# A change to a kernel

A Trainium2 kernel in raw Bass. Each change is traced through the code before it is run; then its result is given, and at the end why.

## The inputs

From the reference program:

~~~python
D_MODEL = 1024
BATCH = 1
SEQ = 1024
DEPTH = 2
DEC_BATCH = 1
DEC_SEQ = 32
PAST_LEN = 256
CHUNK = 64
QBLOCK = 128
HEAD_DIM = 64
N_RET = 6
N_FOX = 6
N_DIFF = 6
DIFF_QK = HEAD_DIM // 2
RET_W = N_RET * HEAD_DIM
FOX_W = N_FOX * HEAD_DIM
DIFF_W = N_DIFF * HEAD_DIM
MIX_W = RET_W + FOX_W + DIFF_W
IN_W = 4 * RET_W + 3 * FOX_W + N_FOX + 3 * DIFF_W
D_FF = 4 * D_MODEL
ROPE_THETA = 10000.0
EPS = 1e-6
FORGET_BIAS = 3.0
kernel_name = 'hybrid_streaming_encoder_step'
_drawn_inputs = setup_inputs
def setup_inputs(seed: int = 0) -> dict:
    key = jax.random.key(seed)
    ks = jax.random.split(key, 32)
    f32 = jnp.float32
    def nrm(k, shape, scale):
        return jax.random.normal(k, shape, f32) * scale
    return {
        'x_prompt': nrm(ks[0], (BATCH, SEQ, D_MODEL), 1.0),
        'x_sample': nrm(ks[1], (DEC_BATCH, DEC_SEQ, D_MODEL), 1.0),
        'cache_fox_k': nrm(ks[2], (DEPTH, DEC_BATCH, PAST_LEN, N_FOX, HEAD_DIM), 1.0),
        'cache_fox_v': nrm(ks[3], (DEPTH, DEC_BATCH, PAST_LEN, N_FOX, HEAD_DIM), 1.0),
        'cache_fox_logf': jax.nn.log_sigmoid(nrm(ks[4], (DEPTH, DEC_BATCH, PAST_LEN, N_FOX), 1.0) + FORGET_BIAS),
        'cache_diff_k': nrm(ks[5], (DEPTH, DEC_BATCH, PAST_LEN, N_DIFF, HEAD_DIM), 1.0),
        'cache_diff_v': nrm(ks[6], (DEPTH, DEC_BATCH, PAST_LEN, N_DIFF, HEAD_DIM), 1.0),
        'state_ret': nrm(ks[7], (DEPTH, DEC_BATCH, N_RET, HEAD_DIM, HEAD_DIM), 0.5),
        'c_prompt': nrm(ks[8], (BATCH, D_MODEL), 1.0),
        'c_sample': nrm(ks[9], (DEC_BATCH, D_MODEL), 1.0),
        'norm1_g': 1.0 + nrm(ks[10], (DEPTH, D_MODEL), 0.05),
        'norm2_g': 1.0 + nrm(ks[11], (DEPTH, D_MODEL), 0.05),
        'w_ada': nrm(ks[12], (DEPTH, D_MODEL, 6 * D_MODEL), D_MODEL ** -0.5),
        'b_ada': nrm(ks[13], (DEPTH, 6 * D_MODEL), 0.02),
        'w_in': nrm(ks[14], (DEPTH, D_MODEL, IN_W), D_MODEL ** -0.5),
        'b_forget': FORGET_BIAS + nrm(ks[15], (DEPTH, N_FOX), 0.1),
        'ret_norm_g': 1.0 + nrm(ks[16], (DEPTH, RET_W), 0.05),
        'ret_norm_b': nrm(ks[17], (DEPTH, RET_W), 0.02),
        'lam_q1': nrm(ks[18], (DEPTH, DIFF_QK), 0.1),
        'lam_k1': nrm(ks[19], (DEPTH, DIFF_QK), 0.1),
        'lam_q2': nrm(ks[20], (DEPTH, DIFF_QK), 0.1),
        'lam_k2': nrm(ks[21], (DEPTH, DIFF_QK), 0.1),
        'diff_norm_g': 1.0 + nrm(ks[22], (DEPTH, DIFF_W), 0.05),
        'w_out': nrm(ks[23], (DEPTH, MIX_W, D_MODEL), MIX_W ** -0.5),
        'w_up': nrm(ks[24], (DEPTH, D_MODEL, D_FF), D_MODEL ** -0.5),
        'w_down': nrm(ks[25], (DEPTH, D_FF, D_MODEL), D_FF ** -0.5),
        'final_g': 1.0 + nrm(ks[26], (D_MODEL,), 0.05),
    }
def setup_inputs(seed=0):
    import zlib
    import numpy as np
    out = dict(_drawn_inputs(seed))
    spreads = {}
    factors = {'cache_fox_logf': 12.008,
     'ret_norm_g': 3.54,
     'ret_norm_b': 8.0,
     'lam_q1': 3.147,
     'lam_q2': 2.898,
     'lam_k2': 5.83,
     'diff_norm_g': 2.706}
    for name, (base, spread) in spreads.items():
        noise = np.random.default_rng([zlib.crc32(name.encode()), seed]).standard_normal(out[name].shape)
        drawn = base * np.exp(spread * noise) if base else spread * noise
        out[name] = __import__('jax').numpy.asarray(drawn.astype(out[name].dtype))
    for name, factor in factors.items():
        out[name] = (out[name] * factor).astype(out[name].dtype)
    return out
~~~

## The kernel

This version passes the check below. Parts that the changes do not touch are left out, as marked.

~~~python
import numpy as np
import concourse.bass as bass
import concourse.mybir as mybir
D, FF, L = 1024, 4096, 2
TP, TS, PAST, CHUNK = 1024, 32, 256, 64
T = TP + TS
KB = D // 128
HD, PAIRS = 64, 3
GW = 352
GROUPS = T // GW
QT = 9
NKEY = T + PAST
# ... lines 13 to 16 left out
PAIR_BASE = [0, 16, 29]
OUT_BASE = [12, 25, 38]
# ... lines 19 to 21 left out
EPS = 1e-6
# ... lines 23 to 25 left out
def rows(t):
    return 128 if t < 8 else TS
# ... lines 28 to 32 left out
def key_products():
    out = []
    for qb in range(2):
        for kt in range(4 * qb + 4):
            q0 = max(128 * kt, 512 * qb)
            out.append((qb, q0, 512 * (qb + 1) - q0, 128 * kt, 128, kt, kt >= 4 * qb, kt == 0, kt == 4 * qb + 3))
    out += [(2, TP, TS, TP, TS, 8, True, True, False), (2, TP, TS, T, 128, 9, False, False, False),
            (2, TP, TS, T + 128, 128, 10, False, False, True)]
    return out
PRODUCTS = key_products()
# ... lines 43 to 50 stand in the diff
    def mark(self, ins):
        ins.then_inc(self.sem, 1)
        self.k += 1
        return self.k
    def link(self, ins):
        self.eng.wait_ge(self.sem, self.mark(ins))
# ... lines 57 to 64 left out
def build(nc, I, O):
    F32, F32R, BF = mybir.dt.float32, mybir.dt.float32r, mybir.dt.bfloat16
    ALU, ACT, AX = mybir.AluOpType, mybir.ActivationFunctionType, mybir.AxisListType
# ... lines 68 to 79 left out
    h_hi = sb("h_hi", [128, KB * T], F32R)
    h_lo = sb("h_lo", [128, KB * T], F32R)
# ... lines 82 to 90 left out
    head_mean = sb("head_mean", [128, 128])
# ... lines 92 to 96 left out
    consts = sb("consts", [128, 4])
# ... lines 98 to 112 left out
    nm = sb("nm", [128, 9])
    nm_hi = sb("nm_hi", [128, 9], F32R)
    nm_parts = sb("nm_parts", [128, 9, 2])
# ... lines 116 to 131 left out
    kT, e = at("kT", [128, NKEY], F32, region_b)
    qT, e = at("qT", [128, T], F32, e)
    v_tok, e = at("v_tok", [128, 11, 3, HD], F32, e)
    pT, _ = at("pT", [128, 2, 512], F32, e)
    qk_tok, e = at("qk_tok", [128, 2, 256], F32, e)
# ... lines 137 to 144 left out
    stack_k, stack_q = [None, None], [None, None]
    e = own
    for z in range(2):
        stack_k[z], e = at(f"stack_k{z}", [128, NKEY], F32R, e)
        stack_q[z], e = at(f"stack_q{z}", [128, T], F32R, e)
# ... lines 150 to 161 left out
    ps = nc.alloc_psum_tensor("ps", [128, 8, 512], F32)
# ... lines 163 to 165 left out
    passed, const_in, layer_in, act_self, dve_self, pool_hi = S("passed"), S("const_in"), S("layer_in"), S("act_self"), S("dve_self"), S("pool_hi")
# ... lines 167 to 174 left out
        S(n) for n in ("sq_ready", "sq_used", "ms_ready", "rb_ready", "tn_ready", "hi_ready", "lo_ready")]
    up_ps, up_relu, up_hi, up_lo, down_ps, down_kept, sq_kept = [
        S(n) for n in ("up_ps", "up_relu", "up_hi", "up_lo", "down_ps", "down_kept", "sq_kept")]
# ... lines 178 to 180 left out
        S(n) for n in ("f_ps", "f_exp", "f_ln", "f_z", "f_log", "f_turned", "f_tok", "f_cum", "f_rows", "f_wsplit", "f_in",
                       "f_cache", "f_out")]
    M = []
    for m in range(3):
        names = ["proj", "qk_kept", "v_kept", "turned", "qkT_kept", "o_ps", "o_kept", "stat", "rstd", "normed",
                 "mix_turned", "mix_hi_kept", "mix_lo_kept", "kv_out", "cache_k", "cache_v"]
        names += [["u_ps", "state_kept", "s_ps", "s_kept", "gate_ps", "gate_exp", "gate_kept", "y_pre", "y_gated",
                   "decay_in", "state_in", "state_out"],
# ... lines 189 to 195 stand in the diff
    CONSTS = [(ident[:], "c_ident"), (mean_of[:], "c_mean"), (ident_bf[:], "c_ident_bf"), (mask_bf[:], "c_mask"),
              (sel[:], "c_sel"), (head_mean[:], "c_head_mean"), (rope_r[:], "c_rope_r"), (rope_d[:], "c_rope_d"), (kw_t[:], "c_kw"), (qw_t[:], "c_qw"),
              (cd_t[:], "c_cd"), (consts[:], "c_consts"), (final_g[:], "final_g"), (x[:], "x"), (cond[:], "c")]
    LAYER = [(ada_bias[:], "b_ada"), (norm_g[:], "norm_g"), (vec[:], "vec"), (bias_f[:], "b_forget"), (lam_v[:], "lam"),
             (lam_c[:], "c_lam")]
    def settle(e):
        e.sem_inc(passed, 1)
    def from_layer(name, li):
        src = I[name][ds(li, 1)]
        dims = "abcdef"[:len(src.shape) - 1]
        return src.rearrange(f"o {' '.join(dims)} -> (o {dims[0]}) {' '.join(dims[1:])}")
    def pair_ap(a, n):
        src = a[ds(n, 1)]
# ... lines 209 to 214 left out
    with nc.Block() as block:
# ... lines 216 to 233 left out
        def _(pool):
            pool.sem_inc(raw_used, PRIME - 1)
            def split(li, u, uc, slot, width, used):
# ... lines 237 to 239 left out
                pool.tensor_copy(w_hi[:, slot, 0:width], raw[:, uc % 2, 0:width]).then_inc(pool_hi, 1)
                pool.wait_ge(pool_hi, 1)
                pool.sem_clear(pool_hi)
                pool.tensor_tensor(w_lo[:, slot, 0:width], raw[:, uc % 2, 0:width], w_hi[:, slot, 0:width].bitcast(F32),
# ... lines 244 to 249 stand in the diff
                for m in range(3):
                    slots += [0, 1, 2, 0][:UNITS[m]] * PAIRS + [0, 1] * (OUT_UNITS // 2)
                for u, slot in enumerate(slots):
# ... lines 253 to 258 stand in the diff
                        used_after[0] = li * NU + r * 2 + (MLP_BASE + s + 1)
                        split(li, li * (NU // 2) + r + (MLP_BASE // 2 + 1), s, s, UNIT,
                              li * NU + r * 2 + (MLP_BASE + s - 1 + 1))
        @block.tensor
        def _(pe):
            mm = nc.tensor.matmul
            turn = nc.tensor.transpose
# ... lines 266 to 302 left out
            def pairs(m, li):
# ... lines 304 to 306 left out
                with pe.Fori(0, PAIRS) as j:
                    n = li * PAIRS + j
                    ub = li * NU + j * UNITS[m] + PAIR_BASE[m]
                    def turn_qk(t):
                        r, bank = rows(t), 4 + t % 2
                        if t == 0 and m == 0:
                            pe.wait_ge(s["mix_hi_kept"], n * 3 + 1)
                            pe.wait_ge(s["mix_lo_kept"], n * 3 + 1)
# ... lines 315 to 320 stand in the diff
                        turn(ps[:, bank, 128:128 + r], qk_tok[0:r, t % 2, 128:256], ident[0:r, 0:r]).then_inc(s["turned"], 1)
                    pe.wait_ge(w_ready, ub + 3)
                    for t in range(QT):
                        if t >= 2:
                            pe.wait_ge(s["qk_kept"], n * 9 + (t - 1))
                            pe.wait_ge(s["v_kept"], n * 9 + (t - 1))
# ... lines 327 to 333 stand in the diff
                        if t:
                            turn_qk(t - 1)
# ... lines 336 to 338 left out
                    pe.wait_ge(s["qkT_kept"], n * 9 + 9)
# ... lines 340 to 352 left out
            def retention(s, n, ub):
# ... lines 354 to 371 left out
                for i in range(18):
# ... lines 373 to 381 left out
                    bank = 6 + i % 2
# ... lines 383 to 394 left out
                for g in range(GROUPS):
                    for k in range(KB):
                        for w, low in PASSES:
                            last = mm(ps[:, g, 0:GW], w[:, 0, k * 128:(k + 1) * 128],
                                      (h_lo if low else h_hi)[:, k * T + g * GW:k * T + (g + 1) * GW],
                                      start=(k == 0 and w is w_hi and not low), stop=(k == KB - 1 and low == 1))
                    last.then_inc(s["gate_ps"], 1)
# ... lines 402 to 458 stand in the diff
                def score(a, i):
# ... lines 460 to 465 stand in the diff
                    settle(pe)
                    diagonal = diagonal and not (qb == 2 and m == 2)
                    todo = operands(a, True)
                    for y, (sk, sq_, rk) in enumerate(todo):
# ... lines 470 to 475 left out
                    last.then_inc(s["st"], 1)
                def weigh(a, i):
                    qb, q0, w, k0, kr, vt, diagonal, first, end = PRODUCTS[i]
                    g, o, h = a * NP + i, 3 * a + qb, head_of(m, a)
                    if first and o >= 2:
                        pe.wait_ge(s["blocked"], n * (NC * 3) + (o - 1))
                    pe.wait_ge(s["exped"], n * (NC * NP) + (g + 1))
                    settle(pe)
# ... lines 484 to 509 stand in the diff
                c = li * 3 + m
                settle(pe)
                with pe.Fori(0, 2) as r:
                    for s in range(2):
                        pe.wait_ge(w_ready, li * NU + r * 2 + (OUT_BASE[m] + s + 1))
# ... lines 515 to 526 left out
            def forget(li):
# ... lines 528 to 544 left out
                for b in range(2):
                    for t in range(4 * b + 4):
                        c0 = max(128 * t, 512 * b)
# ... lines 548 to 614 left out
        def _(act):
# ... lines 616 to 624 left out
            act.sem_inc(M[2]["rstd_kept"], 1)
# ... lines 626 to 655 left out
            def norm(li, c, which, p):
# ... lines 657 to 659 left out
                for g in range(GROUPS):
# ... lines 661 to 665 left out
                    for k in range(KB):
                        act.wait_ge(tn_ready, c * 24 + (g * KB + k + 1))
                        for a, b, q in segments(g):
                            last = A(h_hi[:, k * T + a:k * T + b], tn[:, k % 2, a - g * GW:b - g * GW], ACT.Identity,
                                     bias=mod[:, shift + k, q:q + 1])
                        last.then_inc(hi_ready, 1)
                done()
            def pairs(m, li):
# ... lines 674 to 676 left out
                if m:
                    fixed, none = consts[:, 3:4], consts[:, 2:3]
                    for z in ((1,) if m == 1 else (0, 1)):
                        own_.mark(A(stack_k[z][96:128, :], none[96:128].to_broadcast([32, NKEY]), ACT.Identity,
                                    bias=fixed[96:128]))
                    if m == 1:
                        own_.mark(A(stack_q[1][64:96, :], none[64:96].to_broadcast([32, T]), ACT.Identity,
                                    bias=fixed[64:96]))
                    own_.restart(settle)
                settle(act)
                with act.Fori(0, PAIRS) as j:
                    n = li * PAIRS + j
                    def turned(t):
                        r, c0 = rows(t), 128 * t
# ... lines 691 to 696 stand in the diff
                        if t == 0:
                            if m:
                                act.wait_ge(s["kv_out"], n * (STORES[m] * 16) + 1)
                                act.wait_ge(s["mix_lo_kept"], n * 3 + 1)
# ... lines 701 to 704 left out
                            else:
                                act.dma_start(kT[:, T:NKEY], pair_ap(I["cache_k"][m - 1], n)).then_inc(s["cache_k"], 16)
# ... lines 707 to 713 stand in the diff
                    turned(8)
                    if m:
                        act.wait_ge(s["qkT_kept"], n * 9 + 9)
                        act.dma_start(pair_ap(O["k"][m - 1], n), kT[:, 0:T]).then_inc(s["kv_out"], 16)
                        act.wait_ge(s["v_kept"], n * 9 + 9)
                        for h in range(2):
                            act.dma_start(pair_ap(O["v_p"][m - 1], n)[:, :, 64 * h:64 * h + 64],
                                          v_tok[:, 0:8, 2 * h, :]).then_inc(s["kv_out"], 16)
                        act.dma_start(pair_ap(O["v_s"][m - 1], n).rearrange("p (h d) -> p h d", h=2),
                                      v_tok[0:TS, 8, 0:3:2, :]).then_inc(s["kv_out"], 16)
# ... lines 724 to 740 left out
                    for i, (bank, c0, w) in enumerate(((4, 0, 512), (5, 512, 512), (3, 1024, 32)) if m == 0 else ()):
                        act.wait_ge(s["mix_turned"], n * 3 + (i + 1))
                        settle(act)
                        if m == 0:
# ... lines 745 to 747 left out
                            A(mix_hi[:, ds(j * T + c0, w)], sq_r[:, c0:c0 + w], ACT.Copy).then_inc(s["mix_hi_kept"], 1)
                    own_.restart(settle)
                if m:
                    act.wait_ge(s["kv_out"], (li + 1) * (PAIRS * STORES[m] * 16) + 1)
# ... lines 752 to 793 stand in the diff
                    if g >= 2:
                        act.wait_ge(s["pv"], n * (NC * NP) + (g - 1))
                    act.wait_ge(s["st"], n * (NC * NP) + (g + 1))
                    A(pT[0:kr, g % 2, 0:w], ps[0:kr, 4 + g % 2, 0:w], ACT.Exp, bias=zero[0:kr]).then_inc(s["exped"], 1)
                def inverse(a, qb):
                    o, h = 3 * a + qb, head_of(m, a)
                    act.wait_ge(s["pv"], n * (NC * NP) + (a * NP + BLOCK_END[qb] + 1))
                    if m == 2 and a % 2:
                        dst = kT
                        if qb == 0:
                            act.wait_ge(s["kv_out"], (n + 1) * (STORES[m] * 16) + 1)
# ... lines 805 to 841 stand in the diff
                        act.wait_ge(s["blocked"], (n + 1) * (NC * 3))
                    else:
                        act.wait_ge(s["scaled"], n * 3 + (g + 1))
                    settle(act)
                    A(mix_hi[:, ds(j * T + g * GW, GW)], qT[:, g * GW:(g + 1) * GW],
                      ACT.Copy).then_inc(s["mix_hi_kept"], 1)
# ... lines 848 to 912 left out
        def _(dve):
# ... lines 914 to 922 left out
                dve.sem_inc(M[m]["mix_lo_kept"], 1)
# ... lines 924 to 984 left out
            def rotate(m, t, bank):
                half = 32 if m == 0 else 16
                r = rows(t)
                tab = rope_r if m == 0 else rope_d
                tmp = rope_tmp
                G = 256 // (2 * half)
                src = ps[0:r, bank, 0:256].rearrange("p (g s d) -> p g s d", g=G, s=2)
                dst = qk_tok[0:r, t % 2, :].rearrange("p (g s d) -> p g s d", g=G, s=2)
                both = tmp[0:r, 0:256].rearrange("p (g s d) -> p g s d", g=G, s=2)
                t2 = tmp[0:r, 256:384].rearrange("p (g d) -> p g d", g=G)
                t1 = tmp[0:r, 384:512].rearrange("p (g d) -> p g d", g=G)
                cos = tab[0:r, t, 0, :].unsqueeze(1).to_broadcast([r, G, half])
                sin = tab[0:r, t, 1, :].unsqueeze(1).to_broadcast([r, G, half])
                own_.mark(v.tensor_tensor(both[:, :, 0, :], src[:, :, 0, :], cos, ALU.mult))
                own_.mark(v.tensor_tensor(both[:, :, 1, :], src[:, :, 1, :], cos, ALU.mult))
                own_.mark(v.tensor_tensor(t2, src[:, :, 1, :], sin, ALU.mult))
                link(v.tensor_tensor(t1, src[:, :, 0, :], sin, ALU.mult))
                own_.mark(v.tensor_tensor(dst[:, :, 0, :], both[:, :, 0, :], t2, ALU.subtract))
                return v.tensor_tensor(dst[:, :, 1, :], both[:, :, 1, :], t1, ALU.add)
            def pairs(m, li):
# ... lines 1005 to 1013 left out
                with dve.Fori(0, PAIRS) as j:
# ... lines 1015 to 1017 left out
                    for t in range(QT):
                        r = rows(t)
# ... lines 1020 to 1028 stand in the diff
                            else:
                                link(last)
                                for h in range(2):
# ... lines 1032 to 1034 left out
                                last.then_inc(s["qk_kept"], 1)
# ... lines 1036 to 1042 left out
            def retention(s, n, j):
# ... lines 1044 to 1064 left out
                for i in range(18):
                    t, h = divmod(i, 2)
                    r = rows(t)
                    if i + 1 < 18:
                        decayed(i + 1)
# ... lines 1070 to 1114 stand in the diff
                    dst = (kT if m == 2 and a % 2 else qT)[64 * h:64 * h + 64, c0:c0 + w]
                    y = qT[64 * h:64 * h + 64, c0:c0 + w]
                    dve.wait_ge(s["inverse"], n * (NC * 3) + (o + 1))
                    last = v.tensor_tensor(dst, ps[64 * h:64 * h + 64, 6 + o % 2, 0:w], dst, ALU.mult)
                    if m == 2 and a % 2:
# ... lines 1120 to 1145 stand in the diff
                    dve.wait_ge(s["o_kept"], n * 18 + 18)
                    o = o_tok[:].rearrange("p t (h d) -> p (t h) d", h=2)
                    sqs = sq_r[:].rearrange("p (a d) -> p a d", d=64)
# ... lines 1149 to 1152 left out
                    v.tensor_reduce(st1[:], sqs, AX.X, ALU.add).then_inc(s["stat"], 1)
# ... lines 1154 to 1224 left out
            def mlp(li):
                begin(dve, li, 10)
                settle(dve)
                with dve.Fori(0, MLP_CHUNKS) as f:
                    n = li * MLP_CHUNKS + f
                    for b in range(FB):
                        for g in range(GROUPS):
# ... lines 1232 to 1237 left out
                            c0 = b * T + g * GW
# ... lines 1239 to 1260 left out
            for g in range(GROUPS):
                dve.wait_ge(rb_ready, 2 * L * 3 + g + 1)
                for k in range(KB):
# ... lines 1264 to 1270 stand in the diff
    def rope(half):
        inv = f(10000.0) ** (-np.arange(half, dtype=f) / f(half))
        ang = pos[:, None] * inv[None, :]
        both = np.stack([np.cos(ang), np.sin(ang)], 1).astype(f)
# ... lines 1275 to 1293 left out
    consts = np.tile(np.array([[EPS, 1.0, 0.0, 0.0]]), (128, 1))
# ... lines 1295 to 1301 left out
    t.update(c_rope_r=rope(32), c_rope_d=rope(16), c_ident_bf=np.eye(128).astype(bf), c_mask=mask.astype(bf),
             c_sel=sel.astype(bf))
# ... lines 1304 to 1351 left out
def kernel(**inputs):
# ... lines 1353 to 1356 left out
    I = {n: nc.dram_tensor(f"in_{n}", a.shape, mybir.dt.from_np(a.dtype), kind="ExternalInput").ap()
# ... lines 1358 to 1360 left out
        I[n] = [I[n + "0"], I[n + "1"]]
# ... lines 1362 to 1367 left out
    parts = []
# ... lines 1369 to 1379 left out
~~~

## The check

Each version is built for the chip and then run in the instruction-level simulator with its race detector on. The run must end, and the outputs must be finite and agree with the reference within bounds. A version can fail by a data race, a semaphore race, a deadlock, NaN or inf, wrong values, a read of memory that it has not written, or a refusal by the build. The simulator fills memory that was never written with NaN and refuses most reads of bytes that still belong to an earlier tile. The race detector takes semaphore waits and drains, with what follows from them, as order. Queue order serves between TensorE's matmuls and transposes, except in the row-tile case below; on another engine it does not order a compute instruction's write after an earlier compute instruction's read, whatever the distance. It also counts as data races, when nothing orders them, two engines on one PSUM bank and 32-partition quadrant, reads included; two matmuls from different row tiles of one tiling mode into one bank and quadrant; and two Pool instructions in which different Q7 cores both read or both write the same 16 partitions, the cores being counted from each operand's start partition. A wait on an engine's compute instruction covers its earlier compute instructions. Most reads of SBUF or PSUM bytes last written under another tensor's name are refused, padding included.

## Change 1, to the kernel above

~~~diff
--- before.py
+++ after.py
@@ -43,8 +43,18 @@
 NP = len(PRODUCTS)
 BLOCK_END = [i for i, p in enumerate(PRODUCTS) if p[8]]
 COMPONENTS = [0, 2, 4]
-STEPS = [0, 13, 11]
-STEPS_AT = {5: [0, 1], 6: [2, 3], 7: [4], 8: [5], 9: [6], 10: [7], 11: [8], 14: [9, 10]}
+ROW_STEPS = [0, 1, 2, 3, 4, "turn 0", 5, 6, 7, 8, "turn 1"]
+STEPS = [[], ["gates 0", "gates 1"] + ROW_STEPS, ROW_STEPS]
+TURNED_TILES = [range(0, 4), range(4, 9)]
+STEP_AT = [3, 4, 5, 6, 7, 8, 9, 10, 11, 12]
+STORES = [0, 4, 4]
+PROJ_BANK = [6, 0, 0]
+MS_BANK = [6, 7, 4]
+EARLY = [0, 1, 2]
+Q_CHUNKS = [(0, 384), (384, 768), (768, T)]
+K_CHUNKS = [(0, 384), (384, 768), (768, NKEY)]
+def split_count(m, a, c):
+    return c * EARLY[m] + a + 1 if a < EARLY[m] else a * 3 + c + 1
 class Chain:
     def __init__(self, eng, sem):
         self.eng, self.sem, self.k = eng, sem, 0
@@ -189,7 +199,7 @@
                   ["step", "step_used", "k_high", "q_high", "copies", "low", "parts", "st", "exped", "pv", "inverse",
                    "blocked", "framed", "sel_kept"],
                   ["step", "step_used", "k_high", "q_high", "copies", "low", "parts", "st", "exped", "pv", "inverse",
-                   "blocked", "framed", "squared", "ms", "rstd_kept", "scaled"]][m]
+                   "blocked", "framed", "at_zero", "fixed", "squared", "ms", "rstd_kept", "scaled"]][m]
         M.append({n: S(f"m{m}_{n}") for n in names})
     def head_of(m, a):
         return a if m == 1 else a // 2
@@ -244,6 +254,23 @@
                                    ALU.subtract).then_inc(w_ready, 1)
                 pool.wait_ge(w_ready, li * NU + u + 1 if isinstance(u, int) else used_after[0])
                 pool.sem_inc(raw_used, 1)
+            def repeat(n, a):
+                s = M[2]
+                for c in range(3):
+                    if c == 0:
+                        pool.wait_ge(s["qkT_kept"], n * 9 + 9)
+                        pool.wait_ge(s["cache_k"], (n + 1) * 16)
+                        pool.wait_ge(s["st"], n * (4 * NP) + (a - 1) * NP)
+                    row_k, row_q = {2: (32, 0), 3: (64, 32)}[a]
+                    (k0, k1), (q0, q1) = K_CHUNKS[c], Q_CHUNKS[c]
+                    settle(pool)
+                    pool.tensor_copy(stack_k[a % 2][row_k:row_k + 32, k0:k1],
+                                     kT[32 * a:32 * a + 32, k0:k1]).then_inc(pool_hi, 1)
+                    pool.wait_ge(pool_hi, 1)
+                    pool.sem_clear(pool_hi)
+                    pool.tensor_copy(stack_q[a % 2][row_q:row_q + 32, q0:q1],
+                                     qT[32 * a:32 * a + 32, q0:q1]).then_inc(s["copies"], 1)
+                    pool.wait_ge(s["copies"], n * 12 + split_count(2, a, c))
             used_after = [None]
             with pool.Fori(0, L) as li:
                 slots = []
@@ -253,6 +280,9 @@
                     before = [v for v in range(u) if slots[v] == slot]
                     last = before[-1] + 1 if before else 0
                     split(li, u, u, slot, UNIT, li * NU + (last + 1))
+                    if u >= PAIR_BASE[2] and u < OUT_BASE[2] and (u - PAIR_BASE[2]) % 3 == 2:
+                        for a in (2, 3):
+                            repeat(li * PAIRS + (u - PAIR_BASE[2]) // 3, a)
                 settle(pool)
                 with pool.Fori(0, 4 * MLP_CHUNKS) as r:
                     for s in range(2):
@@ -315,6 +345,8 @@
                         if t >= 2:
                             pe.wait_ge(s["qkT_kept"], n * 9 + (t - 1))
                         pe.wait_ge(s["qk_kept"], n * 9 + (t + 1))
+                        if t == 0 and m == 2:
+                            pe.wait_ge(s["rstd_kept"], n * 3 + 1)
                         if r < 128:
                             settle(pe)
                         turn(ps[:, bank, 0:r], qk_tok[0:r, t % 2, 0:128], ident[0:r, 0:r])
@@ -327,7 +359,7 @@
                         r = rows(t)
                         for k in range(KB):
                             for w, low in PASSES:
-                                last = mm(ps[0:r, 6 + t % 2, 0:384], (h_lo if low else h_hi)[:, k * T + 128 * t:k * T + 128 * t + r],
+                                last = mm(ps[0:r, PROJ_BANK[m] + t % 2, 0:384], (h_lo if low else h_hi)[:, k * T + 128 * t:k * T + 128 * t + r],
                                           w[:, :, k * 128:(k + 1) * 128],
                                           start=(k == 0 and w is w_hi and not low), stop=(k == KB - 1 and low == 1))
                         last.then_inc(s["proj"], 1)
@@ -402,57 +434,58 @@
                 pe.wait_ge(s["gate_ps"], n * 3 + 3)
                 pe.sem_inc(w_used, 1)
             def attention(m, s, n):
-                NC, NS = COMPONENTS[m], STEPS[m]
+                NC, NS = COMPONENTS[m], len(STEPS[m])
                 pe.wait_ge(s["cache_k"], (n + 1) * 16)
                 pe.wait_ge(s["cache_v"], (n + 1) * 32)
                 pe.wait_ge(s["framed"], n + 1)
                 if m == 1:
                     pe.wait_ge(s["sel_kept"], n + 1)
-                else:
-                    pe.wait_ge(s["rstd_kept"], n * 3 + 1)
+                pe.wait_ge(s["mix_lo_kept"], n * 3 + 1)
                 def operands(a, shifted):
                     if m == 1:
                         return [(stack_k[0], stack_q[0], 128), (stack_k[1], stack_q[1], 98 if shifted else 96)]
                     return [(stack_k[a % 2], stack_q[a % 2], 98 if shifted else 96)]
                 def step(a, k):
-                    base = (n * NC + a) * NS
                     pair = a * NS + k
                     bank = 2 * (pair % 2)
+                    what = STEPS[m][k]
                     if pair >= 2:
                         pe.wait_ge(s["step_used"], n * (NC * NS) + (pair - 1))
-                    if k == 0:
-                        for name in ("k_high", "q_high", "copies", "low"):
-                            pe.wait_ge(s[name], n * NC + (a + 1))
-                    k -= NS - 11
-                    if k < 0:
+                    if what in ("gates 0", "gates 1"):
                         settle(pe)
-                        for c0, w in ((0, 512), (512, 512)) if k == -2 else ((1024, NKEY - 1024),):
+                        for c0, w in ((0, 512), (512, 512)) if what == "gates 0" else ((1024, NKEY - 1024),):
                             last = mm(ps[64:96, bank + c0 % 1024 // 512, 0:w], sel_pair[0:96, a, :], cum_bf[0:96, c0:c0 + w],
                                       start=True, stop=True)
-                    elif k < 9:
-                        r = rows(k)
-                        k0, nk = (0, 128 * (k + 1)) if k < 8 else (TP, TS + PAST)
-                        if m == 1 and k == 0:
+                    elif what in range(9):
+                        r = rows(what)
+                        k0, nk = (0, 128 * (what + 1)) if what < 8 else (TP, TS + PAST)
+                        if what % 3 == 0:
+                            for name in ("k_high", "q_high", "copies", "low"):
+                                pe.wait_ge(s[name], n * (NC * 3) + split_count(m, a, what // 3))
+                            if a == 3:
+                                pe.wait_ge(s["at_zero"], n * 3 + (what // 3 + 1))
+                        if m == 1 and what == 0:
                             pe.wait_ge(s["step_used"], n * (NC * NS) + (a * NS + 2))
                         settle(pe)
                         for b in range((nk + 511) // 512):
                             w = min(512, nk - 512 * b)
-                            diagonal = (k // 4 == b and k < 8) or (k == 8 and m == 1)
+                            diagonal = (what // 4 == b and what < 8) or (what == 8 and m == 1)
                             todo = operands(a, False)
                             for y, (sk, sq_, rk) in enumerate(todo):
-                                last = mm(ps[0:r, bank + b, 0:w], sq_[0:rk, 128 * k:128 * k + r],
+                                last = mm(ps[0:r, bank + b, 0:w], sq_[0:rk, 128 * what:128 * what + r],
                                           sk[0:rk, k0 + 512 * b:k0 + 512 * b + w], start=(y == 0),
                                           stop=(y == len(todo) - 1 and not diagonal), skip_group_check=True)
                             if diagonal:
-                                d0 = 128 * (k % 4) if k < 8 else 0
+                                d0 = 128 * (what % 4) if what < 8 else 0
                                 last = mm(ps[0:r, bank + b, d0:d0 + r], ident_bf[0:r, 0:r], mask_bf[0:r, m - 1, 0:r],
                                           start=False, stop=True, skip_group_check=True)
                     else:
-                        pe.wait_ge(s["parts"], n * NC + (a + 1))
+                        z = int(what[-1])
+                        pe.wait_ge(s["parts"], n * (NC * 2) + (a * 2 + z + 1))
                         settle(pe)
-                        for t in range(8) if k == 9 else (8,):
+                        for t in TURNED_TILES[z]:
                             r = rows(t)
-                            c0 = 128 * (t % 8)
+                            c0 = 128 * (t - 4 * z)
                             last = mm(ps[96:98, bank + c0 // 512, c0 % 512:c0 % 512 + r], nm_parts[0:r, t, :],
                                       ident[0:r, 0:r], start=True, stop=True, skip_group_check=True)
                     last.then_inc(s["step"], 1)
@@ -460,6 +493,10 @@
                     qb, q0, w, k0, kr, vt, diagonal, first, end = PRODUCTS[i]
                     g = a * NP + i
                     if i == 0:
+                        pe.wait_ge(s["step_used"], n * (NC * NS) + (a * NS + STEPS[m].index("turn 0") + 1))
+                        if a == 3:
+                            pe.wait_ge(s["fixed"], n + 1)
+                    elif i == BLOCK_END[0] + 1:
                         pe.wait_ge(s["step_used"], n * (NC * NS) + (a + 1) * NS)
                     if g >= 2:
                         pe.wait_ge(s["exped"], n * (NC * NP) + (g - 1))
@@ -484,26 +521,25 @@
                     c0 = q0 - (512 * qb if qb < 2 else TP)
                     mm(ps[:, 6 + o % 2, c0:c0 + w], v_flat[0:kr, vt, HD * h:HD * h + 128], pT[0:kr, g % 2, 0:w],
                        start=first, stop=end, skip_group_check=True).then_inc(s["pv"], 1)
-                if m == 2:
-                    for k in range(NS):
-                        step(0, k)
                 for a in range(NC):
-                    if m == 1:
-                        for k in range(NS):
+                    if m == 1 or a == 0:
+                        for k in range(NS - 1):
                             step(a, k)
                     score(a, 0)
                     for i in range(NP):
                         if i + 1 < NP:
                             score(a, i + 1)
+                        if i == 1:
+                            step(a, NS - 1)
                         if m == 2 and a + 1 < NC:
-                            for k in STEPS_AT.get(i, ()):
-                                step(a + 1, k)
+                            for k, at_ in enumerate(STEP_AT):
+                                if at_ == i:
+                                    step(a + 1, k)
                         weigh(a, i)
-                pe.wait_ge(s["blocked"], (n + 1) * (NC * 3))
                 if m == 2:
                     for g in range(GROUPS):
                         pe.wait_ge(s["squared"], n * 3 + (g + 1))
-                        mm(ps[:, g, 0:GW], head_mean[:], pT[:, g % 2, 0:GW], start=True,
+                        mm(ps[:, MS_BANK[g], 0:GW], head_mean[:], pT[:, g % 2, 0:GW], start=True,
                            stop=True).then_inc(s["ms"], 1)
             def out_proj(m, li):
                 begin(pe, li, [3, 6, 8][m])
@@ -691,6 +727,11 @@
                         act.wait_ge(s["turned"], n * 9 + (t + 1))
                         A(qT[:, c0:c0 + r], ps[:, 4 + t % 2, 0:r], ACT.Copy, scale=scale)
                         A(kT[:, c0:c0 + r], ps[:, 4 + t % 2, 128:128 + r], ACT.Copy).then_inc(s["qkT_kept"], 1)
+                        if t % 3 == 2:
+                            act.wait_ge(s["qkT_kept"], n * 9 + (t + 1))
+                            for a in range(EARLY[m]):
+                                for part in range(3):
+                                    high(m, s, n, a, t // 3, part)
                     for t in range(QT):
                         r = rows(t)
                         act.wait_ge(s["proj"], n * 9 + (t + 1))
@@ -707,7 +748,7 @@
                                 for h in range(2):
                                     act.dma_start(v_tok[:, 9:11, 2 * h, :], pair_ap(I["cache_v"][m - 1], n)[
                                         :, :, 64 * h:64 * h + 64]).then_inc(s["cache_v"], 16)
-                        A(v_tok[0:r, t, 0:3:2, :], ps[0:r, 6 + t % 2, 256:384].rearrange("p (h d) -> p h d", h=2),
+                        A(v_tok[0:r, t, 0:3:2, :], ps[0:r, PROJ_BANK[m] + t % 2, 256:384].rearrange("p (h d) -> p h d", h=2),
                           ACT.Copy).then_inc(s["v_kept"], 1)
                         if t:
                             turned(t - 1)
@@ -752,42 +793,35 @@
                 else:
                     act.wait_ge(s["state_out"], (li + 1) * (PAIRS * 32) + 1)
                 done()
+            def high(m, s, n, a, c, part):
+                NC = COMPONENTS[m]
+                (k0, k1), (q0, q1) = K_CHUNKS[c], Q_CHUNKS[c]
+                if m == 1:
+                    b, w = 64 * a, 64
+                    sk, sq_ = stack_k[0], stack_q[0]
+                    twice_k, twice_q = stack_k[1][0:64, k0:k1], stack_q[0][64 - b:128 - b, q0:q1]
+                else:
+                    b, w = 32 * a, 32
+                    sk, sq_ = stack_k[a % 2], stack_q[a % 2]
+                    z, y = 32 * ((a + 2) % 3), 32 * ((a + 1) % 3)
+                    twice_k, twice_q = sk[z:z + 32, k0:k1], sq_[y:y + 32, q0:q1]
+                if part == 0:
+                    if a >= EARLY[m] and c == 0:
+                        act.wait_ge(s["st"], n * (NC * NP) + (a - EARLY[m] + 1) * NP)
+                    if a == 0 and c == 2:
+                        act.wait_ge(s["cache_k"], (n + 1) * 16)
+                    A(sk[b:b + w, k0:k1], kT[b:b + w, k0:k1], ACT.Copy).then_inc(s["k_high"], 1)
+                    if a == 3:
+                        A(sk[0:32, k0:k1], kT[96:128, k0:k1], ACT.Copy)
+                elif part == 1:
+                    A(sq_[b:b + w, q0:q1], qT[b:b + w, q0:q1], ACT.Copy).then_inc(s["q_high"], 1)
+                    if a == 3:
+                        A(sq_[0:32, q0:q1], qT[96:128, q0:q1], ACT.Copy).then_inc(s["at_zero"], 1)
+                else:
+                    A(twice_k, kT[b:b + w, k0:k1], ACT.Copy)
+                    A(twice_q, qT[b:b + w, q0:q1], ACT.Copy).then_inc(s["copies"], 1)
             def attention(m, s, n, j):
-                NC, NS = COMPONENTS[m], STEPS[m]
-                def high(a, part):
-                    if m == 1:
-                        b, w = 64 * a, 64
-                        sk, sq_ = stack_k[0], stack_q[0]
-                        twice_k, twice_q = stack_k[1][0:64, :], stack_q[0][64 - b:128 - b, :]
-                    else:
-                        b, w = 32 * a, 32
-                        sk, sq_ = stack_k[a % 2], stack_q[a % 2]
-                        z = 32 * ((a + 2) % 3) if a < 3 else 64
-                        y = 32 * ((a + 1) % 3) if a < 3 else 32
-                        twice_k, twice_q = sk[z:z + 32, :], sq_[y:y + 32, :]
-                    if part == 0:
-                        back = 1 if m == 1 else 2
-                        if a >= back:
-                            act.wait_ge(s["st"], n * (NC * NP) + (a - back + 1) * NP)
-                        if a == 0:
-                            act.wait_ge(s["cache_k"], (n + 1) * 16)
-                            act.wait_ge(s["qkT_kept"], n * 9 + 9)
-                        A(sk[b:b + w, :], kT[b:b + w, :], ACT.Copy).then_inc(s["k_high"], 1)
-                    elif part == 1:
-                        A(sq_[b:b + w, :], qT[b:b + w, :], ACT.Copy).then_inc(s["q_high"], 1)
-                    elif part == 2:
-                        A(twice_k, kT[b:b + w, :], ACT.Copy)
-                        last = A(twice_q, qT[b:b + w, :], ACT.Copy)
-                        if m == 1 or a < 3:
-                            last.then_inc(s["copies"], 1)
-                        else:
-                            own_.link(last)
-                    elif m == 2 and a == 3:
-                        A(sk[0:32, :], kT[96:128, :], ACT.Copy)
-                        A(sq_[0:32, :], qT[96:128, :], ACT.Copy)
-                        act.wait_ge(s["low"], n * NC + (a + 1))
-                        A(sk[96:98, :], consts[96:98, 2:3].to_broadcast([2, NKEY]), ACT.Identity,
-                          bias=consts[96:98, 3:4]).then_inc(s["copies"], 1)
+                NC = COMPONENTS[m]
                 def exps(a, i):
                     qb, q0, w, k0, kr, vt, diagonal, first, end = PRODUCTS[i]
                     g = a * NP + i
@@ -805,37 +839,46 @@
                     else:
                         dst = qT
                     if qb == 0:
-                        act.wait_ge(s["low"], n * NC + min(a + m, NC))
-                        act.wait_ge(s["copies"], n * NC + min(a + m, NC))
+                        split = a + 1 if m == 1 or a % 2 else a + 2
+                        act.wait_ge(s["low"], n * (NC * 3) + 3 * split)
+                        act.wait_ge(s["copies"], n * (NC * 3) + 3 * split)
+                        if m == 2 and a == 2:
+                            act.wait_ge(s["at_zero"], n * 3 + 3)
                     c0, w = ((0, 512), (512, 512), (TP, TS))[qb]
                     d = dst[64 * h:64 * h + 64, c0:c0 + w]
                     own_.link(A(d, ps[64 - 64 * h:128 - 64 * h, 6 + o % 2, 0:w], ACT.Ln, bias=zero[0:64]))
                     A(d, d, ACT.Exp, bias=zero[64 * h:64 * h + 64], scale=-1.0).then_inc(s["inverse"], 1)
-                for part in range(3):
-                    high(0, part)
                 for a in range(NC):
                     for i in range(NP):
                         exps(a, i)
-                        if m == 2 and a + 1 < NC and 1 <= i <= 4:
-                            high(a + 1, i - 1)
-                        if i - 1 in BLOCK_END:
-                            inverse(a, BLOCK_END.index(i - 1))
+                        if m == 2 and EARLY[m] <= a + 1 < NC and i < 6:
+                            high(m, s, n, a + 1, i // 2, i % 2)
+                        if a + 1 == 3 and i == 8:
+                            act.wait_ge(s["low"], n * (NC * 3) + 12)
+                            A(stack_k[1][96:98, :], consts[96:98, 2:3].to_broadcast([2, NKEY]), ACT.Identity,
+                              bias=consts[96:98, 3:4]).then_inc(s["fixed"], 1)
+                        if i == (9 if m == 2 and a == 2 else 4):
+                            inverse(a, 0)
+                        if i == 12:
+                            inverse(a, 1)
                     inverse(a, 2)
                     if m == 1 and a == 0:
-                        for part in range(3):
-                            high(1, part)
+                        for c in range(3):
+                            for part in range(3):
+                                high(m, s, n, 1, c, part)
                 if m == 2:
                     for g in range(GROUPS):
                         if g == 0:
+                            act.wait_ge(s["blocked"], n * (NC * 3) + (NC * 3 - 1))
+                        if g == 2:
                             act.wait_ge(s["blocked"], (n + 1) * (NC * 3))
-                        if g == 2:
                             act.wait_ge(s["ms"], n * 3 + 1)
                         A(pT[:, g % 2, 0:GW], qT[:, g * GW:(g + 1) * GW], ACT.Square,
                           bias=zero).then_inc(s["squared"], 1)
                     for g in range(GROUPS):
                         act.wait_ge(s["ms"], n * 3 + (g + 1))
                         r = kT[:, g * GW:(g + 1) * GW]
-                        own_.link(A(r, ps[:, g, 0:GW], ACT.Ln, bias=eps))
+                        own_.link(A(r, ps[:, MS_BANK[g], 0:GW], ACT.Ln, bias=eps))
                         A(r, r, ACT.Exp, bias=zero, scale=-0.5).then_inc(s["rstd_kept"], 1)
                 for g in range(GROUPS):
                     if m == 1:
@@ -1020,9 +1063,14 @@
                         dve.wait_ge(s["proj"], n * 9 + (t + 1))
                         dve.wait_ge(s["v_kept"], n * 9 + (t + 1))
                         if m == 1:
-                            v.tensor_copy(qk_tok[0:r, t % 2, :], ps[0:r, 6 + t % 2, 0:256]).then_inc(s["qk_kept"], 1)
+                            if t in (4, 7):
+                                low(m, s, n, 0, t // 3 - 1)
+                            v.tensor_copy(qk_tok[0:r, t % 2, :], ps[0:r, PROJ_BANK[m] + t % 2, 0:256]).then_inc(s["qk_kept"], 1)
                         else:
-                            last = rotate(m, t, 6 + t % 2)
+                            if m == 2 and t in (4, 7):
+                                for a in range(2):
+                                    low(m, s, n, a, t // 3 - 1)
+                            last = rotate(m, t, PROJ_BANK[m] + t % 2)
                             if m == 2:
                                 last.then_inc(s["qk_kept"], 1)
                                 dve.wait_ge(s["qk_kept"], n * 9 + (t + 1))
@@ -1070,45 +1118,50 @@
                     dve.wait_ge(s["o_ps"], n * 18 + (i + 1))
                     v.tensor_scalar(o_tok[0:r, t, 64 * h:64 * h + 64], ps[0:r, 6 + i % 2, 0:64],
                                     qw_t[0:r, ds(j * 2 + h, 1)], None, ALU.mult).then_inc(s["o_kept"], 1)
+            def low(m, s, n, a, c):
+                NC = COMPONENTS[m]
+                (k0, k1), (q0, q1) = K_CHUNKS[c], Q_CHUNKS[c]
+                if m == 1:
+                    b, w = 64 * a, 64
+                    sk, sq_ = stack_k[0], stack_q[0]
+                    low_k, low_q = sk[64 - b:128 - b, k0:k1], stack_q[1][0:64, q0:q1]
+                else:
+                    b, w = 32 * a, 32
+                    sk, sq_ = stack_k[a % 2], stack_q[a % 2]
+                    z, y = (32 * ((a + 2) % 3), 32 * ((a + 1) % 3)) if a < 3 else (64, 32)
+                    low_k, low_q = sk[y:y + 32, k0:k1], sq_[z:z + 32, q0:q1]
+                dve.wait_ge(s["k_high"], n * (NC * 3) + split_count(m, a, c))
+                v.tensor_tensor(low_k, kT[b:b + w, k0:k1], sk[b:b + w, k0:k1].bitcast(F32), ALU.subtract)
+                dve.wait_ge(s["q_high"], n * (NC * 3) + split_count(m, a, c))
+                v.tensor_tensor(low_q, qT[b:b + w, q0:q1], sq_[b:b + w, q0:q1].bitcast(F32), ALU.subtract).then_inc(s["low"], 1)
             def attention(m, s, n, j):
-                NC, NS = COMPONENTS[m], STEPS[m]
+                NC, NS = COMPONENTS[m], len(STEPS[m])
                 dve.sem_inc(s["framed"], 1)
-                def low(a):
-                    if m == 1:
-                        b, w = 64 * a, 64
-                        sk, sq_ = stack_k[0], stack_q[0]
-                        low_k, low_q = sk[64 - b:128 - b, :], stack_q[1][0:64, :]
-                    else:
-                        b, w = 32 * a, 32
-                        sk, sq_ = stack_k[a % 2], stack_q[a % 2]
-                        z = 32 * ((a + 2) % 3) if a < 3 else 64
-                        y = 32 * ((a + 1) % 3) if a < 3 else 32
-                        low_k, low_q = sk[y:y + 32, :], sq_[z:z + 32, :]
-                    dve.wait_ge(s["k_high"], n * NC + (a + 1))
-                    v.tensor_tensor(low_k, kT[b:b + w, :], sk[b:b + w, :].bitcast(F32), ALU.subtract)
-                    dve.wait_ge(s["q_high"], n * NC + (a + 1))
-                    v.tensor_tensor(low_q, qT[b:b + w, :], sq_[b:b + w, :].bitcast(F32), ALU.subtract).then_inc(s["low"], 1)
                 def step(a, k):
                     pair = a * NS + k
+                    what = STEPS[m][k]
                     src = psf[:, 1024 * (pair % 2):1024 * (pair % 2) + 1024]
+                    if a >= EARLY[m] and what in (0, 3, 6):
+                        low(m, s, n, a, what // 3)
                     dve.wait_ge(s["step"], n * (NC * NS) + (pair + 1))
-                    k -= NS - 11
-                    if k < 0:
-                        c0, w = (0, 1024) if k == -2 else (1024, NKEY - 1024)
+                    if what in ("gates 0", "gates 1"):
+                        c0, w = (0, 1024) if what == "gates 0" else (1024, NKEY - 1024)
                         last = v.tensor_copy(stack_k[1][64:96, c0:c0 + w], src[64:96, 0:w])
-                    elif k < 9:
-                        r = rows(k)
-                        nk = 128 * (k + 1) if k < 8 else TS + PAST
-                        last = v.tensor_reduce(nm[0:r, k:k + 1], src[0:r, 0:nk], AX.X, ALU.max, negate=True)
+                    elif what in range(9):
+                        r = rows(what)
+                        nk = 128 * (what + 1) if what < 8 else TS + PAST
+                        last = v.tensor_reduce(nm[0:r, what:what + 1], src[0:r, 0:nk], AX.X, ALU.max, negate=True)
                     else:
-                        c0, w = (0, 1024) if k == 9 else (TP, TS)
+                        c0, w = (0, 512) if what == "turn 0" else (512, 512 + TS)
                         last = v.tensor_copy(stack_q[1 if m == 1 else a % 2][96:98, c0:c0 + w], src[96:98, 0:w])
                     last.then_inc(s["step_used"], 1)
-                    if k == 8:
+                    if what in (3, 8):
+                        z = slice(0, 4) if what == 3 else slice(4, 9)
                         dve.wait_ge(s["step_used"], n * (NC * NS) + (pair + 1))
-                        link(v.tensor_copy(nm_hi[:], nm[:]))
-                        own_.mark(v.tensor_copy(nm_parts[:, :, 0], nm_hi[:].bitcast(F32)))
-                        v.tensor_tensor(nm_parts[:, :, 1], nm[:], nm_hi[:].bitcast(F32), ALU.subtract).then_inc(s["parts"], 1)
+                        link(v.tensor_copy(nm_hi[:, z], nm[:, z]))
+                        own_.mark(v.tensor_copy(nm_parts[:, z, 0], nm_hi[:, z].bitcast(F32)))
+                        v.tensor_tensor(nm_parts[:, z, 1], nm[:, z], nm_hi[:, z].bitcast(F32),
+                                        ALU.subtract).then_inc(s["parts"], 1)
                 def block(a, qb):
                     o, h = 3 * a + qb, head_of(m, a)
                     c0, w = ((0, 512), (512, 512), (TP, TS))[qb]
@@ -1120,26 +1173,21 @@
                         link(last)
                         last = v.scalar_tensor_tensor(y, dst, lam_n[64 * h:64 * h + 64], y, ALU.mult, ALU.add)
                     last.then_inc(s["blocked"], 1)
-                low(0)
-                if m == 2:
-                    for k in range(NS):
-                        step(0, k)
+                for a in range(EARLY[m]):
+                    low(m, s, n, a, 2)
                 for a in range(NC):
-                    if m == 1:
-                        if a:
-                            low(a)
-                        for k in range(NS):
+                    if m == 1 or a == 0:
+                        for k in range(NS - 1):
                             step(a, k)
-                    elif a + 1 < NC:
-                        low(a + 1)
+                    step(a, NS - 1)
+                    ahead = range(NS - 1) if m == 2 and a + 1 < NC else ()
+                    first = 8 if a == 2 else 3
+                    for k in ahead[:first]:
+                        step(a + 1, k)
                     block(a, 0)
-                    if m == 2 and a + 1 < NC:
-                        for k in range(9):
-                            step(a + 1, k)
+                    for k in ahead[first:]:
+                        step(a + 1, k)
                     block(a, 1)
-                    if m == 2 and a + 1 < NC:
-                        for k in range(9, NS):
-                            step(a + 1, k)
                     block(a, 2)
             def post(m, s, n, j):
                 if m == 0:
@@ -1264,7 +1312,6 @@
                     xs = x[:, k * T + g * GW:k * T + (g + 1) * GW]
                     v.scalar_tensor_tensor(xs, xs, final_g[:, k:k + 1], rb[:, g % 2, :], ALU.mult, ALU.mult).then_inc(
                         y_ready, 1)
-STORES = [0, 4, 4]
 def tables():
     f = np.float32
     pos = np.concatenate([np.arange(TP), PAST + np.arange(TS), np.zeros(96)]).astype(f)
~~~

### Trace

1. Hunks in diff order.
- Constants: STEPS become label lists (13 for m=1, 11 for m=2); STEP_AT, PROJ_BANK, MS_BANK, EARLY, Q_CHUNKS, K_CHUNKS and split_count are added; STORES moves up.
- Semaphores `at_zero`, `fixed` are added for m=2.
- Pool gains `repeat`, writing duplicate rows of stack_k/stack_q for a=2,3 and incrementing `copies`.
- PE: a `rstd_kept` wait moves into `turn_qk`; projection banks become 0/1 for m=1,2; steps wait per chunk; the two turns now take tiles 0..3 and 4..8; "turn 1" runs inside the product loop; the final `blocked` wait is dropped; MS_BANK is 6,7,4.
- Act: `high` is chunked, run early in projection; `fixed` and the inverses move.
- DVE: `low` is chunked and early; the steps are reordered.

2. Counts of `k_high`. For m=2 EARLY=2: a<2 gives c*2+a+1, values 1..6; a=2 gives 7,8,9; a=3 gives 10,11,12. Act issues c-major for a=0,1, then a=2 and a=3. For m=1 EARLY=1: a=0 gives 1..3, a=1 gives 4..6. Both match the order of issue.

3. `copies` has two producers in m=2: Act (1..6) and Pool (7..12). Could they race? Pool's first increment follows `st >= n*4*NP + NP`, all scores of component 0. PE's scores follow the steps of a=0, which wait `copies` up to split_count(2,0,2)=5. Act's sixth increment (a=1, c=2) is not covered by 5. Does anything order it before Pool's? `exped` of exp 0 follows it on Act's queue; score(0,2) waits `exped >= 1`, and a wait on an instruction covers its earlier ones. So st reaching NP covers Act's six.

4. Pool's rows. For a=2, b=64: z=32*((4)%3)=32, y=0, so twice_k goes to rows 32..64 and twice_q to rows 0..32. For a=3 high rows are 96..128, copied at zero, low_k at y=32, low_q at z=64; twice_k at 64 and twice_q at 32. Stack_k: rows 0 high, 32 low, 64 high; stack_q: 0 high, 32 high, 64 low. The products are high·high, low·high and high·low. Pool's (64,32) agrees. Rows 96..127 of stack_k[1] get kT's high from part 0, then 96:98 are set to consts, and stack rk is 96 or 98.

5. Does a=3 part 0 overwrite stack_k[1] rows 96..128 while component 1 reads it? Act waits `st >= n*.. + (3-2+1)*NP` = 2NP, all component 1 scores done. Pool for a=3 waits (a-1)*NP=2NP as well; a=2 waits NP. DVE's low(a) waits k_high, which follows.

6. Pool core rule: the copy reads kT rows 64..95 and writes rows 32..63. Two Pool instructions in which different cores both read or both write the same 16 partitions are a race unless ordered. K copy then `wait pool_hi`, and q copy then wait `copies >= n*12+split_count`. For a=2, c=0 that is 7. Each is waited before the next. The preceding `split` ends with its own wait on w_ready. Covered. Does the clear of `pool_hi` race? It follows Pool's own wait, with no other user printed.

7. Can Pool's `repeat` deadlock on weights? It sits after unit u=31 in pair 0 (29+2), and pe waits `w_ready >= ub+3` with ub=li*NU+j*3+29, that is, units 29..31. Those are split before repeat, so projection proceeds. Next pair's units come after repeat, needing st 2NP only. The raw loader merely stalls until raw_used. No cycle for pairs.

8. Pool waits `qkT_kept >= n*9+9`, `cache_k >= (n+1)*16`, then reads kT rows 64..127. Who overwrites kT or qT afterwards? `inverse(a,qb)` writes dst = qT or kT at rows 64h. Component 0: h=0, dst=qT rows 0..64; split = a+2 = 2, so low and copies >= 6. Qualified: a=0 and a=1 share rows 0..64. Component 1: kT rows 0..64, split 2, also 6. Component 2: h=1, qT rows 64..128, split 4: low and copies 12, plus at_zero 3. Component 3 kT rows 64..: split 4. Pool's and DVE's reads are covered, Act's own reads of a=3 precede in queue: q_high is covered by DVE's low, and at_zero by the wait.

9. Is kT read by Act's part 0 at a=3 (`A(sk[0:32], kT[96:128])`) before inverse(3)'s kT write? It precedes at_zero on the queue.

10. Deadlock at inverse(2,0): issued at i==9 in a=2. It waits copies 12, needing Pool's st 2NP, met; Pool repeats a=3 freely. low 12 is needed: DVE's low(3,c) lies in steps 0,3,6, and `first=8` when a==2, so steps 0..7 precede block(2,0). Step k=6 is low c=2. Steps need PE's `step` counts: STEP_AT puts k at i=3..12, so k=0..6 at i=3..9. DVE's step k=6 calls low before its wait, so needs step k≤5 done, PE at i=8. Act waits at i=8 `fixed`: `low >= 12`, before exp 9. PE reaches step(3,5) at i=8, after score(2,9), which needs exped of g-1, exp index 7. Good: exps 0..8 are issued prior.

11. For PE step(3,5) it waits `step_used >= pair-1`, so DVE step 3's use; label index 5 is "turn 0" (ROW_STEPS[5]). Thus index 5 is "turn 0" and number 6 has index 7. `low` is called on `what in (0,3,6)`, so number 6 is at index 7, the eighth of first=8, k=0..7. This corrects the reading of k in step 10: the label 6 is index 7. DVE's low(3,2) then needs index 6 (label 5) done, which PE issues at i=9 after score(2,10). That score needs `exped` for exp 8, issued by Act before its i=8 wait on `low >= 12`. PE does not need exp 9 there, so no cycle. Index 7 comes at i=10 after score(2,11), needing exp 9, which Act issues once `low` is 12. inverse(2,0) follows exp 9, then DVE's block(2,0). weigh(2,12) waits blocked >= 7, which is block(2,0). It closes.

12. Other components. a=0: DVE takes step(0,10) ("turn 1"), PE issues it at i=1, and score(0,4), run at i=3, waits all 11 steps. score(0,0) waits index 5+1=6; products 0..3 use queries 0..511, the columns of tiles 0..3 in "turn 0". a=1: block(0,2) precedes step(1,10) on DVE, and inverse(0,2) precedes exp(1,0) on Act; consistent. For m=1, "turn 1" is index 12, also at i=1, and low(1,c) is called at labels 0,3,6 while Act's high(1) follows inverse(0,2); consistent.

13. Early `high` reads kT 768..1312 at c=2: it waits `cache_k` at a=0, and a=1 follows on the same queue; tiles 6..8 were waited via `qkT_kept >= n*9+9`. Stack writes for a new pair come after Act saw every exp, and low 12 and copies 12, of the old one. Operands of 32 partitions at starts 0, 32, 64, 96 are ordinary; Pool's operands are SBUF only.

14. Projection banks 0 and 1. Could DVE still be reading the previous pair's step banks 0..3? score(3,4) waited `step_used` at (a+1)*NS, all 44, so no. Bank 4 in `turn_qk(0)` waits `rstd_kept >= n*3+1`; with the initial increment of 1 that covers the previous pair's three Ln reads.

15. The mean-square tail, m=2. The removed PE line is `pe.wait_ge(s["blocked"], (n + 1) * (NC * 3))`, which meant 12 blocks of the pair. Now PE waits only `squared >= n*3 + (g+1)` and writes `ps[:, MS_BANK[g], 0:GW]`, banks 6, 7, 4. DVE's blocks read `ps[64h.., 6 + o % 2, 0:w]`. The last two are o=10 (a=3, qb=1) in bank 6 and o=11 (a=3, qb=2) in bank 7.
- g=0: Act waits blocked >= n*12+11 before Square 0, so blocks 0..10 are done. The matmul into bank 6 is after o=10's read. Closed.
- g=1: Square 1 has no wait of its own; the line requiring (n+1)*12 sits under `if g == 2`. PE sees `squared >= n*3+2` and writes bank 7, partitions 0..127, columns 0..351. Block o=11 reads bank 7, partitions 64..127, columns 0..31.

16. Is there another path from DVE's o=11 read to that matmul? DVE starts it on `inverse >= n*12+12`, given by Act's Exp in inverse(3,2), which precedes the squares. Act then needs only blocked 11, which block(3,1) supplied. PE's last waits in weigh(3,14) concern `exped`, and the newest `blocked` wait is weigh(3,12)'s, o-1=10. `ms` and `squared` carry nothing from block 11. So the matmul into bank 7 and the DVE read are unordered. The bytes overlap too: columns 0..31 of partitions 64..127. In time the DVE op would probably finish first, but the race detector takes waits as order. The Trainium skill's PSUM page says TensorE writing a bank and quadrant that VectorE reads at once raises a collision and must be guarded by semaphore per bank and quadrant.

17. g=2: bank 4 was last read by exps on Act itself, and Square 2 waits blocked 12. Squares 0 and 1 read qT columns 0..703; block 11 writes qT columns 1024..1055, so those data are safe. Only bank 7 is exposed.

18. Weighing: counts, copies and the ordering of waits close, and no deadlock appeared. The unguarded write is met on every pair of m=2, on every schedule as far as order goes, since no semaphore chain exists. Values would likely still be right. The forecast is a data race on PSUM bank 7 between the g=1 mean-square matmul and the final DVE block read.

Verdict before the run: it fails with a data race (chance of passing: 6 in 100).

### Result

The version failed with a data race.

~~~text
PsumBankConflict: PSUM bank conflict (core 0): PE WRITE(ps) and the earlier DVE READ(ps) both use PSUM bank 7, partitions 64-95, and nothing orders them: the earlier instruction is DVE instruction #976 and engine PE is only synchronized with DVE instructions through #975.
Prior Instruction I-9520 : DVE TensorTensor wait:S[m2_inverse]>=R[DVE_tmp_9478] out=[dt.float32@kT_100_set+84992:[[1312, 64], [1, 32]]] in=[dt.float32@ps_set+265728:[[4096, 64], [1, 32]], dt.float32@kT_100_set+84992:[[1312, 64], [1, 32]]] op=AluOpType.mult  update:S[dve_self]++1
Current Instruction I-4533 :  PE Matmult wait:S[m2_squared]>=R[PE_tmp_4252] out=[dt.float32@ps_set+3584:[[4096, 128], [1, 352]]] in=[dt.float32@pT_103_set+512:[[1024, 128], [1, 352]], dt.float32@head_mean_61_set:[[128, 128], [1, 128]]] start_tensor_calc=True stop_tensor_calc=True tile_size=(128, 128) tile_position=(0, 0)  update:S[m2_ms]++1
~~~

## Trying a fix

Steps 15 and 16 found this: DVE instruction #976 is block o=11's `tensor_tensor` from bank 7, partitions 64-95 here, while PE, synchronized through #975, writes the bank for g=1. PE needs the twelfth `blocked` before that matmul; Square 1 may stay early.

~~~diff
--- before.py
+++ after.py
@@ -540,4 +540,6 @@
                     for g in range(GROUPS):
                         pe.wait_ge(s["squared"], n * 3 + (g + 1))
+                        if g == 1:
+                            pe.wait_ge(s["blocked"], (n + 1) * (NC * 3))
                         mm(ps[:, MS_BANK[g], 0:GW], head_mean[:], pT[:, g % 2, 0:GW], start=True,
                            stop=True).then_inc(s["ms"], 1)
~~~

The twelfth `blocked` increment follows the read of bank 7, so the g=1 matmul comes after it. Bank 6 is closed by Square 0's wait for eleven blocks and bank 4 by Square 2. Block 11 needs only `inverse`, already given by Act, so no cycle arises, and the next pair's increments come after this wait. The risk left is a fault in the next pair or in left-out lines that the early stop hid. Chance of passing: 88 in 100.

The patched version passed the check.

The run confirms that the wait placed before the g=1 matmul ends the race and that no second fault was hidden; it says nothing of a chip, on which the patched version was not run. It is a real cure: the twelfth `blocked` follows the last DVE read of bank 7. Given up is that matmul's overlap with the last block. Act's wait, moved from `g == 2` to `g == 1`, would hold Square 1 too.

## Why change 1 failed

The deciding rule, two engines on one bank and quadrant, is stated by the check, and the Trainium skill's PSUM page makes it a hardware error when the accesses meet. Before the change, the mean-square matmuls wrote banks 0 to 2, and PE waited for all of the pair's blocks ahead of them. The change both moved the g=1 matmul into bank 7 and dropped that wait. On a chip the short DVE read probably ends before two Squares do; no run shows that.

The trace in hindsight. The forecast was right, and by the real cause: step 15 found the g=1 write into bank 7 without the wait, and step 16 ruled out every other chain. Step 10, "Step k=6 is low c=2", is false: label 6 has index 7, PE issues it at i=10, and low(3,2) needs index 6 from i=9, as step 11 corrects. Step 7, "needing st 2NP only", leaves out the waits of `repeat` for `qkT_kept` at n*9+9 and `cache_k` at (n+1)*16; PE waits for both before the pair's first score, so that count of `st` implies them. Step 16's "would probably finish first" is a guess, not run. The patched version passes with the split counts, Pool copies and step order unchanged, which settles the deadlock and ordering doubts of steps 3 to 14 for the check.

To carry over. When a full completion wait is replaced by partial ones and PSUM banks are reassigned, list for each new bank the last read or write by each other engine, and check that some chain of waits orders that particular write after it; a wait that only a later write follows does not.
